# Transformer block: sparse attention, pooling mix, gated merge, MLP with seven-product blocking

A Trainium2 kernel in Tile, and a series of changes to it. Each change is traced through the code, then its result is given.

The kernel streams weight columns into `raw` tiles, splits each fp32 tile into a high and a low `float32r` part, and multiplies with three products per pair on the PE. The attention and pooling branches are merged into `GB`. Then `w_out` and the MLP run as two-by-two block products with seven multiplications (`A11`, `S1`, `S3`, `S2`, `A12`, `A22`, `S4`), most of whose weight sums are built in DRAM tiles of `sums` by a copy and an accumulating DMA. Generators in `side` are advanced by `step_side()` between matmuls, so that evacuations, sums and splits are emitted among the PE work. Accesses to the same bytes are ordered as the code emits them, and `until` holds an emission back until a flag such as `formed` or `done` is set.

## The inputs

The reference program's inputs, by name, type and shape:

~~~text
x: float32 [1, 512, 1024]
norm_mix: float32 [1, 1024]
w_in: float32 [1, 1024, 4400]
w_pool: float32 [1, 4, 128, 128]
pool_scale: float32 [1, 512]
pe_k: float32 [1, 32, 64]
pe_v: float32 [1, 32, 64]
w_ck1: float32 [1, 2048, 256]
w_ck2: float32 [1, 256, 64]
w_cv1: float32 [1, 2048, 256]
w_cv2: float32 [1, 256, 64]
w_proj_pool: float32 [1, 512, 1024]
w_proj_nsa: float32 [1, 1024, 1024]
w_out: float32 [1, 1024, 1024]
norm_mlp: float32 [1, 1024]
w_ff1: float32 [1, 1024, 4096]
w_ff2: float32 [1, 4096, 1024]
norm_final: float32 [1024]
~~~

## The kernel

This version passes the check below. Parts that the changes do not touch are left out, as marked.

~~~python
from collections import deque
from contextlib import ExitStack, nullcontext
import numpy as np
import concourse.bacc as bacc
import concourse.bass as bass
import concourse.tile as tile
from concourse import mybir
from concourse._compat import with_exitstack
from concourse.bass_utils import run_bass_kernel_spmd
from concourse.masks import make_identity
F32 = mybir.dt.float32
FR = mybir.dt.float32r
AF = mybir.ActivationFunctionType
ALU = mybir.AluOpType
AX = mybir.AxisListType
D = 1024
S = 512
DFF = 4096
NH = 16
NPAIR = NH // 2
DH = 64
NT = S // 128
S_BANKS, T_BANKS, F_BANKS = 3, 2, 2
LAG, PLAG = 5, 2
P_BUFS, PT_BUFS = 6, 3
CMP_AT = 4
BIG = 1e30
EPS = 1e-6
C_COS, C_SIN, C_MASK, C_COSC, C_SINC, C_RC, C_VAL, C_CM = 0, 512, 1024, 1536, 1568, 1600, 1616, 1620
N_CST = 1620 + 128
# ... lines 31 to 35 left out
    def tables(pos):
        ang = (inv[p % (DH // 2)][:, None] * pos.astype(np.float32)[None, :]).astype(np.float32)
        return np.cos(ang).astype(np.float32), (np.sin(ang).astype(np.float32) * sign)
# ... lines 39 to 51 left out
def trunk(ctx: ExitStack, tc: tile.TileContext, A, out):
    nc = tc.nc
    PE, ACT, DVE, POOL = nc.tensor, nc.scalar, nc.vector, nc.gpsimd
    PSUM = bass.MemoryType.PSUM
    def pool(name, **kw):
        return tc.tile_pool(name=name, bufs=1, reuse_waits="tile", **kw)
# ... lines 58 to 65 left out
    ident = cp.tile([128, 128], F32, name="ident")
    eps_t = cp.tile([128, 1], F32, name="eps_t")
    R1 = cp.tile([128, 8, S], FR, name="R1")
    R2 = cp.tile([128, 8, S], FR, name="R2")
    MA = cp.tile([128, 8, S], F32, name="MA")
    GB = cp.tile([128, 8, S], F32, name="GB")
    GBf = GB.rearrange("p j t -> p (j t)")
    WL, LD = [], []
    RAW = 4
    def add_w(key, ap):
        WL.append((key, len(LD)))
        LD.append(ap)
    def cols(w, c0, n=128):
        return w[:, c0:c0 + n].rearrange("(k p) c -> p k c", p=128)
    def add_cols(key, w, c0):
        add_w(key, [(cols(w, c0), 0)])
# ... lines 82 to 99 left out
    IN_COLS = {"ck": 1536, "cv": 1664, "ks": 1792, "kw": 2048}
    P1 = ("ck ks u0 wk0 wk1 u1 wk2 u2 kw wk3 cv u3 V0 V1 V2 wv0 q0 wv1 ga0 wv2 wpool q1 wv3 ga1 q5 "
          "ga2 q2 pp0 q6 pp1 q7 pp2 q3 pp3 q4").split()
    FILL2 = "gb0 gb1 gb2 ga3 gb3 ga4 gb4 ga5 gb5 ga6 gb6 ga7 gb7".split()
    EARLY_GA = sum(k[:2] == "ga" for k in P1)
    for k in P1 + FILL2:
        add_key(k)
    for j in range(8):
        add_cols(f"pn{j}", w_pn, 128 * j)
    MLP0 = len(LD)
    LAST = 3
    FIRST = ("A11", "A12"), ("S1", "S3", "S2"), ("A22", "S4")
    IN_TURN = ("A11", "S3", "S1", "S2", "A12", "A22", "S4")
    OUT_TURN = ("A11", "A11", "S1", "S1", "S3", "A12", "S3", "A12", "A22", "A22", "S2", "S4", "S2", "S4")
    LAST_TURN = ("A11", "S1", "S3", "S2", "A12", "A22", "S4")
    dp = ctx.enter_context(tc.tile_pool(name="sums", bufs=1, space=bass.MemoryType.DRAM))
    jobs, late = [], []
    def quarters(layer, c, g):
        if layer == 2:
            w, c = (w_o, 0) if c == "o" else (w_f2, c)
            return {f"{i + 1}{j + 1}": w[1024 * c + 512 * j + 256 * g:1024 * c + 512 * j + 256 * g + 256,
                                            512 * i:512 * i + 512].rearrange("(k p) c -> p k c", p=128)
                    for i in range(2) for j in range(2)}
        o = 1024 * c + 512 * g
        return {f"{i + 1}{j + 1}": w_f1[512 * j:512 * j + 512, o + 256 * i:o + 256 * i + 256].rearrange(
            "(k p) c -> p k c", p=128) for i in range(2) for j in range(2)}
    def add_group(layer, c, g):
        q = quarters(layer, c, g)
        of = {"A" + k: v for k, v in q.items()}
        final = c in (LAST, "o") and layer == 2
        for o in ("S1", "S3", "S2", "S4")[:4 if final else 4 - layer]:
            of[o] = dp.tile(list(q["11"].shape), F32, name=f"{o}_{layer}{c}{g}")
        jobs.append((of["S1"], q["21"], q["22"]))
        jobs.append((of["S3"], q["11"], q["21"]))
        if late:
            jobs.append(late.pop())
        if layer == 1:
            late.append((of["S2"], of["S1"], q["11"]))
        if final:
            jobs.append((of["S2"], of["S3"], q["22"]))
            jobs.append((of["S4"], of["S2"], q["12"]))
        return of
    SUM_OF, PLUS = {}, {}
    SUMS = {"S2": "S4", "A12": "S4"}, {"S3": "S2", "A22": "S2", "S2": "S4"}
    def add_turn(layer, c, of, turn):
        for g, o in turn:
            key = f"{o}{layer}{c}{g}"
            to = SUMS[layer - 1].get(o) if "S4" not in of[g] else None
            if to:
                SUM_OF[key] = f"{to}{layer}{c}{g}"
            if layer == 2 and "S4" not in of[g] and o == "S4":
                PLUS[len(WL)] = len(LD)
                LD.append([(of[g]["A12"], 0)])
            if o not in of[g]:
                WL.append((key, key))
                continue
            WL.append((key, len(LD)))
            LD.append([(of[g][o], 0)])
    of = [add_group(2, "o", g) for g in range(2)]
    add_turn(2, "o", of, [(g, o) for o in LAST_TURN for g in range(2)])
    for c in range(4):
        of = [add_group(1, c, g) for g in range(2)]
        if c == 0:
            turn = [(g, o) for os in FIRST[:1] for o in os for g in range(2)]
            turn += [(g, o) for os in FIRST[1:] for g in range(2) for o in os]
        else:
            turn = [(g, o) for g in range(2) for o in IN_TURN]
        add_turn(1, c, of, turn)
        of = [add_group(2, c, g) for g in range(2)]
        seen = {}
        turn = []
        for o in OUT_TURN if c < LAST else [o for o in LAST_TURN for g in range(2)]:
            g = seen.get(o, 0)
            seen[o] = g + 1
            turn.append((g, o))
        add_turn(2, c, of, turn)
    dest = {}
    raws, hls = {}, {}
# ... lines 178 to 180 left out
    def emit_load():
        i = st["load"]
        if i >= len(LD):
            return False
        segs = LD[i]
# ... lines 186 to 188 left out
        if not by_name() or st["kept"] < RAW:
            st["kept"] += by_name()
            t = wp.tile([128, 1024], F32, tag="raw", bufs=RAW, name=f"raw{i}")
# ... lines 192 to 198 left out
            began = nc.sync.dma_start(v[:, :, o:o + s.shape[2]], s)
        raws[i] = (t, a, b)
        for _ in range(sums_after(i)):
            make_sum(began)
        if i >= len(P1) + len(FILL2) + 4 and (len(begun) > 2 or begun and st["sums"] == len(jobs)):
            add_sum()
        return True
    def sums_after(i):
        if i < len(P1) + len(FILL2):
            return 2 * (i >= len(P1) + 3)
        return i % 2 if i < MLP0 else i % 3 == 0
    def by_name():
        return st["load"] >= MLP0
    def give_back(*tiles):
        spare.extend(tiles)
        while spare and by_name() and emit_load():
            pass
    def make_sum(load):
        if st["sums"] < len(jobs):
            to, q, _ = jobs[st["sums"]]
            while any(q is jobs[n][0] for n in begun):
                add_sum()
            with tc.issue_after(load.ins):
# ... lines 222 to 224 left out
    def add_sum(behind=None):
        to, _, q = jobs[begun.popleft()]
        with tc.issue_after(behind.ins) if behind else nullcontext():
            POOL.dma_start(to, q, accum_op=ALU.add)
    part = {}
    mode = {"pool": False, "first": POOL}
    def slot_of(i):
        if st["kept"]:
            if st["pairs"] < 2:
                st["pairs"] += 1
                slots_hl.append([wp.tile([128, 1024], FR, tag=f"w{e}", bufs=2, name=f"w{e}{i}") for e in "hl"])
# ... lines 236 to 238 left out
        return [wp.tile([128, 1024], FR, tag=f"w{e}", bufs=2, name=f"w{e}{i}") for e in "hl"]
    def group_steps(i):
        key, at = WL[i]
        if i in PLUS:
            while st["load"] <= PLUS[i]:
                assert emit_load()
            t = raws.pop(PLUS[i])[0]
# ... lines 246 to 250 left out
        else:
            while st["load"] <= at:
                assert emit_load()
            t = raws.pop(at)[0]
# ... lines 255 to 270 left out
    def emit_prep_half():
        i = st["prep"]
        if i >= len(WL):
            return
        if WL[i][0][0] in "AS":
# ... lines 276 to 282 left out
        if "h" not in part:
            while st["load"] <= at:
                assert emit_load()
            if WL[i][0] in dest:
                h, l = dest[WL[i][0]][:2]
            else:
                h, l = slot_of(i)
            part.update(h=h, l=l, half=0)
        h, l = part["h"], part["l"]
        t, a, b = raws[at]
        n = a * b
        cut = (a // 2) * b
        sl = slice(0, cut) if part["half"] == 0 else slice(cut, n)
        if sl.stop > sl.start:
            if mode["first"] is POOL:
                POOL.tensor_scalar(h[:, sl], t[:, sl], 1.0, 1.0, op0=ALU.mult, op1=ALU.mult)
            else:
                ACT.activation(h[:, sl], t[:, sl], AF.Copy)
            eng = POOL if mode["first"] or part["half"] and mode["pool"] else DVE
            eng.tensor_tensor(l[:, sl], t[:, sl], h[:, sl].bitcast(F32), op=ALU.subtract)
        if part["half"] == 0:
            part["half"] = 1
# ... lines 305 to 307 left out
        raws.pop(at)
        if st["load"] > RAW + MLP0:
            give_back(t)
        else:
# ... lines 312 to 315 left out
    def ahead():
        i = st["prep"]
        if i >= len(WL) or i > st["use"] + 3:
            return
        if st["kept"] and WL[i][0] not in dest:
            if sum(WL[j][0] not in dest for j in range(st["use"] - 1 - st["hold"], i)) < max(2, len(slots_hl)):
                emit_prep_half()
            return
# ... lines 324 to 327 left out
    def use(key):
        i = st["use"]
        st["use"] += 1
        assert WL[i][0] == key, (WL[i][0], key)
        while st["prep"] <= i:
            emit_prep_half()
        return hls.pop(i)
    def mms(ps, prods, first=True, last=True):
        n = len(prods)
        for j, (a, b) in enumerate(prods):
            PE.matmul(ps, a, b, start=first and j == 0, stop=last and j == n - 1, skip_group_check=True)
    def split_products(aH, aL, bH, bL):
        return [(aH, bH), (aH, bL), (aL, bH)]
    def pieces(ps, prods, k=4):
        n = len(prods)
        step = (n + k - 1) // k
        for s in range(0, n, step):
# ... lines 345 to 349 left out
    def step_side():
        for _ in range(len(side)):
            g = side.popleft()
            try:
# ... lines 354 to 357 left out
    def drain_side():
        while side:
            step_side()
    def run(gen):
        for _ in gen:
            step_side()
# ... lines 364 to 366 left out
    def fm_products(wH, wL, xT, sub=0, nk=8, tok=slice(0, S)):
        prods = []
        for k in range(nk):
            prods += split_products(wH[:, k, 128 * sub:128 * sub + 128], wL[:, k, 128 * sub:128 * sub + 128],
                                    xT[0][:, k, tok], xT[1][:, k, tok])
        return prods
    def fm_halves(keys, psp, posts, tag, xT):
        ws, ps = [], []
        for h in range(2):
            tok = slice(256 * h, 256 * h + 256)
            for i, k in enumerate(keys):
                if h == 0:
                    ws.append(use(k))
                    ps.append(psp.tile([128, S], F32, tag=tag[0], bufs=tag[1], name="psF"))
# ... lines 381 to 394 left out
    def fm(key, psp, post, xT=hT, sub=0, nk=8, bank=None):
        wH, wL = use(key) if isinstance(key, str) else key
        tag, bufs = bank or ("F", f_banks[0])
        ps = psp.tile([128, S], F32, tag=tag, bufs=bufs, name="psF")
# ... lines 399 to 403 left out
    def bcast(v, n):
        return bass.AP(tensor=v.tensor, offset=v.offset, ap=[[0, 128], [1, n]])
    POOL.memset(eps_t, EPS)
    tick = cp.tile([128, 1], F32, name="tick")
# ... lines 408 to 410 left out
    oT = op.tile([128, 8, S], F32, name="oT")
# ... lines 412 to 414 left out
    cst = ap.tile([128, N_CST], F32, name="cst")
    KH = [ap.tile([128, 4, 2, 128], FR, name=f"KH{g}") for g in range(2)]
    KL = [ap.tile([128, 4, 2, 128], FR, name=f"KL{g}") for g in range(2)]
    VV = ap.tile([128, 4, 2, 2, 128], FR, name="VV")
    GT = ap.tile([128, NT, 48], F32, name="GT")
    KC = [ap.tile([128, 64], FR, name=f"KC{g}") for g in range(2)]
    VC = [[ap.tile([128, 128], FR, name=f"VC{g}{o}") for o in range(2)] for g in range(2)]
    PC = ap.tile([128, NT, 2, 64], FR, name="PC")
# ... lines 423 to 428 left out
    grow = p0.tile([1, D], F32, name="grow")
    ones = p0.tile([1, 128], F32, name="ones")
    xt = [p0.tile([128, D], F32, name=f"x{i}") for i in range(NT)]
# ... lines 432 to 447 left out
    identR = cp.tile([128, 128], FR, name="identR")
    POOL.memset(ones, 1.0)
    psg = [ps1.tile([128, 512], F32, tag="M", bufs=2, name="psM") for _ in range(2)]
    for h in range(2):
        PE.matmul(psg[h], ones, grow[:, 512 * h:512 * h + 512], start=True, stop=True)
    def behind(made):
        return tc.issue_after(made.ins)
    rr = [p0.tile([128, 4], F32, name=f"r{i}") for i in range(NT)]
    trs = {}
    def sums0(i, shared=False):
        junk = p0.tile([128, D], F32, tag="junk", bufs=1, name="junk")
# ... lines 459 to 470 left out
    def turn0(i):
        trs[i] = []
        for a in range(2):
            pt = ps1.tile([128, 4, 128], F32, tag="V", bufs=4, name="psTr")
            for k in range(4):
                PE.transpose(pt[:, k, :], xt[i][:, 512 * a + 128 * k:512 * a + 128 * k + 128], ident)
            trs[i].append(pt)
# ... lines 478 to 527 left out
    turning = []
    def rope(ps, scale, done, out=None):
        assert not turning
        turning.append(1)
# ... lines 532 to 547 left out
    def k_done(br):
        def done(k):
            for _ in range(2 * br):
                yield
# ... lines 552 to 561 left out
    Q = {}
    Q_BUFS = 4
    def split_q(p, q, gap=0):
        t = ap.tile([128, 2, S], FR, tag="Q", bufs=Q_BUFS, name="Q")
# ... lines 566 to 574 left out
    def turned_q(p):
        if p < Q_BUFS:
            return lambda q: split_q(p, q)
        return lambda q: ()
    def place_of(p):
        return None if p < Q_BUFS else oT[:, p, :]
    def later_q(p):
        yield from split_q(p, oT[:, p, :], 2)
    with ExitStack() as c1:
        p1 = c1.enter_context(pool("p1"))
        rope_tiles = [p1.tile([128, S], F32, name=n) for n in ("rx", "rs")]
# ... lines 586 to 591 left out
        pec = p1.tile([128, 36], F32, name="pec")
        wkt = [p1.tile([128, 1024], FR, name=f"wkt{e}") for e in range(2)]
# ... lines 594 to 596 left out
        def cmp_first(kv):
            def post(ps):
                kc = GBf[:, 0:1024].rearrange("p (g t) -> p g t", g=2)
                for g in range(2):
                    ACT.activation(kc[0:64, g, :], ps[64 * g:64 * g + 64, :], AF.Copy)
                    ACT.activation(kc[64:128, g, 0:S - 1], ps[64 * g:64 * g + 64, 1:S], AF.Copy)
                a = GBf[:, 1024:2048].rearrange("p (j n) -> p j n", j=16)
                POOL.memset(a[:, :, 31:64:32], 0.0)
                o = 0 if kv == "k" else 16
                for g in range(2):
                    v = bass.AP(tensor=kc.tensor, offset=kc[:, g, :].offset,
                                ap=[list(kc.ap[0]), [2, 16], [16, 31]])
                    DVE.tensor_tensor(a[:, :, 32 * g:32 * g + 31], v,
                                      pec[:, o:o + 16, None].to_broadcast([128, 16, 31]), op=ALU.add)
                t = p1.tile([128, 16, 128], FR, tag="cA", bufs=1, name="cA")
                DVE.tensor_copy(t[:, :, 0:64], a)
                DVE.tensor_tensor(t[:, :, 64:128], a, t[:, :, 0:64].bitcast(F32), op=ALU.subtract)
                cA[kv] = t
# ... lines 615 to 617 left out
        def cmp_mlp1(kv, i):
            if i == 0:
                cps[kv] = ps1.tile([128, 256], F32, tag="V", bufs=4, name="psC1")
# ... lines 621 to 631 left out
        def cmp_rest(kv, ps):
# ... lines 633 to 653 left out
            pt = ps1.tile([128, 2, 64], F32, tag="M", bufs=2, name="psM")
            for i in range(2):
                PE.transpose(pt[:, i, :], b[:, 128 * i:128 * i + 128], ident[0:64, 0:64])
            gt = p1.tile([128, 2, 64], F32, tag="cg", bufs=2, name="cg")
# ... lines 658 to 660 left out
            pm = ps1.tile([128, 2, 64], F32, tag="M", bufs=2, name="psM")
            if kv == "k":
# ... lines 663 to 667 left out
                kk = p1.tile([128, 2, 64], F32, name="kk")
# ... lines 669 to 690 left out
        wpl = [p1.tile([128, 4, 128], FR, name=f"wpl{e}") for e in range(2)]
# ... lines 692 to 694 left out
        yd = [p1.tile([128, 4, S], FR, name=f"yd{e}") for e in range(2)]
        mixing = []
        def pool_mix(g):
            def post(ps):
                w = 2 << g
                assert not mixing
                mixing.append(g)
                u = oTf[:, 528 * (g % 2):528 * (g % 2) + 528]
                DVE.memset(u[:, 0:16], 0.0)
                ACT.activation(u[:, 16:], ps, AF.Copy)
                yield
                cur = u
                sh = 1
                while sh < w:
                    nx = GBf[:, 2560 + 528 * (sh % 3 - 1):2560 + 528 * (sh % 3)]
                    DVE.tensor_tensor(nx[:, sh:], cur[:, sh:], cur[:, 0:16 + S - sh], op=ALU.add)
                    cur = nx
                    sh *= 2
                    yield
                d = GBf[:, 2048:2560]
                DVE.scalar_tensor_tensor(d, cur[:, 16:], 1.0 / w, u[:, 16:], op0=ALU.mult, op1=ALU.subtract)
                yield
                DVE.tensor_tensor(d[:, 0:w], cur[:, 16:16 + w], cst[:, C_RC:C_RC + w], op=ALU.mult)
                DVE.tensor_tensor(d[:, 0:w], d[:, 0:w], u[:, 16:16 + w], op=ALU.subtract)
                ACT.activation(yd[0][:, g, :], d, AF.Copy)
                DVE.tensor_tensor(yd[1][:, g, :], d, yd[0][:, g, :].bitcast(F32), op=ALU.subtract)
                mixing.clear()
            return post
        def project_v():
            psv = [ps1.tile([128, 304], F32, tag="V", bufs=4, name=f"psV{i}") for i in range(NT)]
# ... lines 725 to 744 left out
        def pool_out(g):
            ps = ps1.tile([128, S], F32, tag="M", bufs=2, name="psM")
# ... lines 747 to 752 left out
        pr = ps1.tile([128, 36], F32, tag="M", bufs=2, name="psM")
# ... lines 754 to 776 left out
                def post(ps, j=i):
                    ACT.activation(MA[:, j, :], ps, AF.Tanh, scale=0.5)
# ... lines 779 to 783 left out
                    def post(ps, j=2 * i + e):
                        if j < EARLY_GA:
                            DVE.scalar_tensor_tensor(MA[:, j, :], MA[:, j, :], 1.0, ps, op0=ALU.add, op1=ALU.mult)
                        else:
                            ACT.activation(MA[:, j, :], ps, AF.Copy)
# ... lines 789 to 793 left out
    OT = hT
    def merge(j, ps):
        DVE.scalar_tensor_tensor(GB[:, j, :], GB[:, j, :], 1.0, ps, op0=ALU.add, op1=ALU.mult)
        DVE.tensor_tensor(GB[:, j, :], GB[:, j, :], MA[:, j, :], op=ALU.add)
    with ExitStack() as c2:
        p2 = c2.enter_context(pool("p2"))
        ps2 = c2.enter_context(pool("ps2", space=PSUM))
        def fill2():
            for k in FILL2:
                i = int(k[-1])
                def post(ps, i=i, a=k[1] == "a"):
                    if not a:
                        ACT.activation(GB[:, i, :], ps, AF.Tanh, scale=0.5)
                        return
                    ACT.activation(ps, ps, AF.Tanh, scale=0.5)
                    DVE.scalar_tensor_tensor(MA[:, i, :], ps, 1.0, MA[:, i, :], op0=ALU.add, op1=ALU.mult)
# ... lines 810 to 813 left out
            early[0] = use("pn0") + (ps2.tile([128, S], F32, tag="F", bufs=F_BANKS, name="psF"),)
# ... lines 815 to 830 left out
        def proj_k(w, k):
            mms(w[2], split_products(w[0][:, k, :], w[1][:, k, :], OT[0][:, k, :], OT[1][:, k, :]),
                first=k == 0, last=k == 7)
# ... lines 834 to 837 left out
        def fill(n=1):
            for _ in range(n):
                if next(filler, True):
                    return False
                fdone[0] += 1
            return True
        PTc = {}
        def cmp_scores(p):
            g = p // 4
            ps = ps2.tile([128, NT, 2, 64], F32, tag="S", bufs=S_BANKS, name="psC")
# ... lines 848 to 851 left out
            w = p2.tile([128, NT, 2, 64], F32, tag="cw", bufs=1, name="cw")
            s8 = p2.tile([128, 3, 8], F32, tag="c8", bufs=1, name="c8")
# ... lines 854 to 878 left out
            pt = ps2.tile([128, S], F32, tag="S", bufs=S_BANKS, name="psT")
# ... lines 880 to 882 left out
            t = p2.tile([128, S], FR, tag="pc", bufs=1, name="pc")
# ... lines 884 to 896 left out
        PT = {}
        O = {}
        def score_pe(i):
# ... lines 900 to 902 left out
            ps = ps2.tile([128, S], F32, tag="S", bufs=S_BANKS, name="psS")
# ... lines 904 to 911 left out
        def blocks(i):
            p, half, br, qb, h = slots[i]
            nb = qb + 1
            if half == 0:
                return [(b, 128 * nb * b, nb) for b in range(2)]
            return [(br, 0, nb)]
        def smax(i):
            p, half, br, qb, h = slots[i]
            ps = live[i]
            if h == 0:
                shared[0] = p2.tile([128, 3, 4], F32, tag="sm", bufs=4, name="sm")
            b0 = h * len(blocks(i))
            sm = shared[0][:, :, b0:b0 + len(blocks(i))]
            P = p2.tile([128, S], F32, tag="P", bufs=P_BUFS, name="P")
# ... lines 926 to 943 left out
        def invert(i):
            n = 2 * len(blocks(i))
            DVE.reciprocal(shared[0][:, 2, 0:n], shared[0][:, 1, 0:n])
# ... lines 947 to 957 left out
        def pt_tile(i):
            p, half, br, qb, h = slots[i]
            key = (p, br, qb)
            if key not in PT:
                PT[key] = [p2.tile([128, 4, 2, 128], FR, tag=f"PT{e}", bufs=PT_BUFS, name="PT") for e in range(2)]
            return PT[key]
        def turn_pe(i):
# ... lines 965 to 967 left out
            pt = ps2.tile([128, S], F32, tag="T", bufs=T_BANKS, name="psT")
# ... lines 969 to 971 left out
        def turn_views(i):
            h = slots[i][4]
            pt, n = live[i]
            tH, tL = pt_tile(i)
            return pt[:, 0:128 * n].rearrange("p (a c) -> p a c", c=128), tH[:, 0:n, h, :], tL[:, 0:n, h, :]
        def turn_hi(i):
            src, dH, dL = turn_views(i)
            ACT.activation(dH, src, AF.Copy)
        def turn_lo(i):
            src, dH, dL = turn_views(i)
            DVE.tensor_tensor(dL, src, dH.bitcast(F32), op=ALU.subtract)
            live.pop(i)
        def pv(i):
            p, half, br, qb, h = slots[i]
            g = p // 4
            if (p, half) not in O:
                O[p, half] = [ps2.tile([128, 2, 2, 128], F32, tag="O", bufs=1, name="psO"), 2 if half == 0 else 4]
# ... lines 989 to 1002 left out
        def o_evac(p, half):
            ps = O.pop((p, half))[0]
            t = p2.tile([64, 2, 2, 128], F32, tag="ot", bufs=1, name="ot")
# ... lines 1006 to 1020 left out
        for i in range(n + LAG + PLAG):
# ... lines 1022 to 1040 left out
            if 0 <= i - 2 < n:
                last = weight(i - 2)
            if i % 4 == 3 and len(begun) > 1:
                add_sum(last)
            if 0 <= t < n:
                turn_lo(t)
            step_side()
            want = done0 + (total - done0) * (i + 1) // (n + LAG + PLAG)
            while fdone[0] < want and fill():
                pass
            if i < 5:
# ... lines 1052 to 1059 left out
        early[1] = use("pn1") + (ps2.tile([128, S], F32, tag="F", bufs=F_BANKS, name="psF"),)
# ... lines 1061 to 1072 left out
    XX = p3.tile([128, NT, D], F32, name="x1")
    X1 = [XX[:, t, :] for t in range(NT)]
    sq = p3.tile([128, NT, 8], F32, name="sq")
    for t in range(NT):
        nc.sync.dma_start(X1[t], x_d[128 * t:128 * t + 128, :])
    def bank():
        return ps3.tile([128, S], F32, tag="B", bufs=8, name="psB")
    def fm3(key, post, xT):
        wH, wL = use(key)
        ps = bank()
        for _ in pieces(ps, fm_products(wH, wL, xT)):
            step_side()
        post(ps)
    p4 = ctx.enter_context(pool("p4"))
    MAf = MA.rearrange("p j t -> p (j t)")
    def quarter(f, i):
        return f[:, 1024 * i:1024 * i + 1024].rearrange("p (k t) -> p k t", k=4)
    XQ = {b: quarter(MAf, i) for i, b in enumerate(("11", "12", "21", "22"))}
    XT = quarter(GBf, 0)
    turned = [0]
    Rf = [R.rearrange("p j t -> p (j t)") for R in (R1, R2)]
    XB = {b: [quarter(f, i) for f in Rf] for i, b in enumerate(("11", "21", "22", "T1"))}
    slots_hl.insert(0, [p4.tile([128, 1024], FR, name=f"w3{e}") for e in "hl"])
    give_back(p4.tile([128, 1024], F32, name="raw5"))
    def square_sum(t, h, first=0):
        junk = p4.tile([128, 512], F32, tag="junk", bufs=1, name="junk")
        e = int(h != first)
        ACT.activation(junk, X1[t][:, 512 * h:512 * h + 512], AF.Square, accum_out=sq[:, t, e:e + 1])
        if e == 0:
            DVE.tensor_scalar(sq[:, t, 2:3], sq[:, t, 0:1], 1.0 / D, EPS, op0=ALU.mult, op1=ALU.add)
    def normed(t, out_t):
        ACT.activation(sq[:, t, 3:4], sq[:, t, 1:2], AF.Sqrt, bias=sq[:, t, 2:3], scale=1.0 / D)
        DVE.reciprocal(sq[:, t, 4:5], sq[:, t, 3:4])
        for h in range(2):
            c = slice(512 * h, 512 * h + 512)
            DVE.scalar_tensor_tensor(out_t[:, c], X1[t][:, c], sq[:, t, 4:5], gB[:, c], op0=ALU.mult, op1=ALU.mult)
    def until(ready):
        while not ready():
            assert side
            step_side()
    def pair(f, i):
        return f[:, 512 * i:512 * i + 512]
    class Wide:
        def __init__(self, c, ready, B, banks=None):
            self.c, self.ready, self.B, self.banks = c, ready, B, banks
            self.U = [pair(MAf, 4 + f) for f in range(2)]
            self.ps, self.done, self.seen = {}, set(), {}
        X = {"A11": ("a", "11"), "S1": ("d", "T1"), "A12": ("a", "21"), "S2": ("b", "T2"), "S4": ("d", "22"),
             "S3": ("c", "T3"), "A22": ("c", "T4")}
        AFTER = {"A12": "A11", "S4": "S1", "A22": "S3"}
        def pe(self, o):
            name, y = self.X[o]
            part = self.seen.get(o, 0)
            self.seen[o] = part + 1
            fresh = o not in self.AFTER
            if part == 0:
                until(lambda: self.ready(y) and (fresh or self.AFTER[o] in self.done))
                if fresh:
                    self.ps[name] = self.banks[name] if self.banks else [bank() for _ in range(2)]
            w, n = use(f"{o}2{self.c}{part}"), 0
            for f in range(2):
                for k in range(2):
                    for u, v in ((0, 0), (0, 1), (1, 0)):
                        PE.matmul(self.ps[name][f], self.B[y][u][:, 2 * part + k, 128 * f:128 * f + 128], w[v][:, k, :],
                                  start=fresh and part == 0 and k == u == v == 0, stop=part == 1 and k == 1 and u == 1,
                                  skip_group_check=True)
                        n += 1
                        if n % 3 == 0:
                            ahead()
                            step_side()
            if part == 1:
                side.append(self.take(o, self.ps[name]))
        def by_tile(self, o, post):
            name, y = self.X[o]
            until(lambda: self.ready(y) and self.AFTER[o] in self.done)
            w = [use(f"{o}2{self.c}{part}") for part in range(2)]
            st["hold"] = 1
            for f in range(2):
                for k in range(4):
                    for u, v in ((0, 0), (0, 1), (1, 0)):
                        PE.matmul(self.ps[name][f], self.B[y][u][:, k, 128 * f:128 * f + 128], w[k // 2][v][:, k % 2, :],
                                  start=False, stop=k == 3 and u == 1, skip_group_check=True)
                    if f and k == 1:
                        st["hold"] = 0
                    ahead()
                    step_side()
                self.add(o, f, self.ps[name][f])
                post(f)
            self.done.add(o)
        def add(self, o, f, ps):
            i, j = {"A12": (0, 0), "S4": (0, 1), "A22": (1, 0)}.get(o, (1, 1))
            x = XX[:, 2 * j + f, 512 * i:512 * i + 512]
            DVE.tensor_tensor(x, x, ps, op=ALU.subtract if i else ALU.add)
        def take(self, o, ps):
            yield
            if o == "A12" and self.c == LAST:
                for _ in range(5):
                    yield
            for f in range(2):
                if o in ("A11", "S2"):
                    if o == "A11" and self.c in (0, "o"):
                        ACT.activation(self.U[f], ps[f], AF.Copy)
                    else:
                        DVE.tensor_tensor(self.U[f], self.U[f], ps[f], op=ALU.add if o == "A11" else ALU.subtract)
                else:
                    self.add(o, f, ps[f])
            self.done.add(o)
        def fold(self, gap):
            for i, j in ((1, 1), (0, 1), (1, 0)):
                for f in range(2):
                    x = XX[:, 2 * j + f, 512 * i:512 * i + 512]
                    DVE.tensor_tensor(x, x, self.U[f], op=ALU.subtract if i else ALU.add)
                    for _ in range(gap):
                        yield
    with ExitStack() as c3:
        q3 = c3.enter_context(pool("q3"))
        gB = q3.tile([128, D], F32, name="gB1")
        nc.sync.dma_start(gB, bcast(A["norm_mlp"][0], D))
        def operand(name, *shape):
            return [q3.tile([128, *shape, 4, 256], FR, name=name + e) for e in "HL"]
        MB = {b: operand("m" + b) for b in ("11", "T1", "T3")}
        M2, MT = operand("m2", 2), operand("mT", 2)
        for i in range(2):
            MB[("21", "22")[i]] = [m[:, i] for m in M2]
            MB[("T4", "T2")[i]] = [m[:, i] for m in MT]
        formed = set()
        def two(x):
            return x.rearrange("p (h t) -> p h t", h=2)
        def split(x, hi, lo):
            ACT.activation(hi, x, AF.Copy, scale=0.5)
            DVE.scalar_tensor_tensor(lo, x, 0.5, hi.bitcast(F32), op0=ALU.mult, op1=ALU.subtract)
        def split_m(j):
            x, n = GB[:, j, :], j % 4
            if j < 4:
                split(x[:, 0:256], *(m[:, n, :] for m in MB["11"]))
                DVE.tensor_tensor(x[:, 0:256], x[:, 0:256], x[:, 256:], op=ALU.subtract)
                return
            split(two(x), *(m[:, :, n, :] for m in M2))
            y = GB[:, n, :]
            DVE.tensor_tensor(y[:, 256:], x[:, 256:], y[:, 256:], op=ALU.subtract)
            DVE.tensor_tensor(x[:, 256:], x[:, 256:], y[:, 0:256], op=ALU.add)
            DVE.tensor_tensor(x[:, 0:256], x[:, 256:], x[:, 0:256], op=ALU.subtract)
        def split_t(j):
            x, n = GB[:, j, :], j % 4
            if j < 4:
                split(x[:, 0:256], *(m[:, n, :] for m in MB["T1"]))
                return
            split(GB[:, n, 256:], *(m[:, n, :] for m in MB["T3"]))
            split(two(x), *(m[:, :, n, :] for m in MT))
        def rest():
            yield
            split_m(7)
            yield
            split_t(6)
            yield
            split_t(7)
            formed.update(MB)
        for j in range(2, 8):
            def post(ps, j=j):
                merge(j, ps)
                for n in (0, 1) if j == 2 else (j - 1,):
                    split_m(n)
                if j > 2:
                    split_t(j - 3)
                if j == 7:
                    split_t(5)
            fm3(f"pn{j}", post, OT)
        formed.update(("11", "T1"))
        side.append(rest())
        banks = {}
        for name in "bacd":
            banks[name] = [bank() for _ in range(2)]
        wo = Wide("o", lambda b: b in formed, MB, banks)
        def to_fm(t, h):
            xs = q3.tile([128, D], F32, tag="xs", bufs=2, name="xs")
            square_sum(t, h, 1 - h)
            normed(t, xs)
            for _ in range(6):
                yield
            th, sl = t // 2, slice(128 * (t % 2), 128 * (t % 2) + 128)
            for a in range(2):
                pt = bank()
                for k in range(4):
                    PE.transpose(pt[:, 128 * k:128 * k + 128], xs[:, 512 * a + 128 * k:512 * a + 128 * k + 128], ident)
                src = pt[:, :].rearrange("p (k c) -> p k c", k=4)
                b = f"{a + 1}{th + 1}"
                if b != "12":
                    ACT.activation(XB[b][0][:, :, sl], src, AF.Copy)
                ACT.activation(XQ[b][:, :, sl], src, AF.Copy)
                if b != "12":
                    DVE.tensor_tensor(XB[b][1][:, :, sl], src, XB[b][0][:, :, sl].bitcast(F32), op=ALU.subtract)
                yield
            if th == 0:
                return
            for o, d, x, y in (("T1", XT, XQ["11"], XQ["12"]), ("T3", XQ["12"], XQ["22"], XQ["12"]),
                               ("T2", XQ["11"], XQ["22"], XT), ("T4", XQ["21"], XQ["11"], XQ["21"])):
                DVE.tensor_tensor(d[:, :, sl], x[:, :, sl], y[:, :, sl], op=ALU.add if o == "T2" else ALU.subtract)
                ACT.activation(XB[o][0][:, :, sl], d[:, :, sl], AF.Copy)
                yield
                DVE.tensor_tensor(XB[o][1][:, :, sl], d[:, :, sl], XB[o][0][:, :, sl].bitcast(F32), op=ALU.subtract)
            turned[0] += t == 3
        def summed():
            while "S2" not in wo.done:
                yield
            yield from wo.fold(1)
            for t in (2, 3):
                square_sum(t, 1, 1)
                yield
            while "A12" not in wo.done:
                yield
            for t in (0, 1):
                square_sum(t, 0)
                yield
        def begin(t, h):
            g = to_fm(t, h)
            next(g)
            side.append(g)
        side.append(summed())
        for o in LAST_TURN[:-2]:
            for g in range(2):
                wo.pe(o)
        wo.by_tile("A22", lambda f: begin(f, 1))
        wo.by_tile("S4", lambda f: begin(2 + f, 0))
    a4 = ctx.enter_context(pool("a4"))
    for b in ("T2", "T3", "T4"):
        XB[b] = [a4.tile([128, 4, 256], FR, name=f"x{b}{e}") for e in "HL"]
    YB = {b: [a4.tile([128, 4, 256], FR, name=f"y{b}{e}") for e in "HL"]
          for b in ("11", "21", "22", "T1", "T2", "T3", "T4")}
    YF = {"11": quarter(GBf, 0), "12": quarter(GBf, 1), "21": quarter(GBf, 2), "22": quarter(MAf, 1)}
    def product(ps, key, first, mm):
        w, n = use(key), 0
        for f in range(2):
# ... lines 1305 to 1312 left out
    class Group:
        def __init__(self, c, g, Y):
            self.c, self.g, self.Y = c, g, Y
            self.s = pair(GBf, 6 + g)
            self.u2, self.u3, self.c21 = pair(MAf, 6 + g), pair(MAf, 0), pair(MAf, 1)
            self.ps, self.done = {}, set()
        def pe(self, o):
            key = f"{o}1{self.c}{self.g}"
            until(lambda: o not in self.NEEDS or self.NEEDS[o] in self.done)
            if not self.done:
                side.append(self.main())
            name, x, *at = self.X[o]
            def mm(out, w, f, k, u, v, **kw):
                PE.matmul(out, w[u][:, k, 128 * f:128 * f + 128], XB[x][v][:, k, :], **kw)
            if not at:
                self.ps[name] = bank()
            product(self.ps[name], key, not at, mm)
            if at:
                side.append(self.last(name, *at))
            self.done.add(o)
        NEEDS = {"A12": "s", "A22": "u3", "S4": "u2"}
        X = {"A11": ("a", "11"), "S2": ("b", "T2"), "S3": ("c", "T3"), "S1": ("d", "T1"),
             "A12": ("a", "21", 0, 0), "A22": ("c", "T4", 1, 0), "S4": ("d", "22", 0, 1)}
        def main(self):
            while "A11" not in self.done:
                yield
            ACT.activation(self.s, self.ps["a"], AF.Copy)
            self.done.add("s")
            while not {"S1", "S2", "S3"} <= self.done:
                yield
            yield
            DVE.tensor_tensor(self.u2, self.s, self.ps["b"], op=ALU.subtract)
            DVE.tensor_tensor(self.u3, self.ps["c"], self.u2, op=ALU.add)
            self.done.add("u3")
            yield
            DVE.tensor_tensor(self.u3, self.ps["d"], self.u3, op=ALU.add)
            self.done.add("u2")
            yield from self.Y.act(self.u3, self.g, 1, 1)
        def last(self, name, f, th):
            yield
            if name == "a":
                yield from self.Y.act(self.ps["a"], self.g, f, th)
                return
            to = {"c": self.c21, "d": self.u2}[name]
            DVE.tensor_tensor(to, self.ps[name], self.u2, op=ALU.add)
            yield from self.Y.act(to, self.g, f, th)
    def halves(x, f):
        return x[:, 2 * f:2 * f + 2, :]
    class Hidden:
        def __init__(self):
            self.here = set()
            for f in range(2):
                side.append(self.sums(f))
        def split(self, b, f, src):
            hi, lo = (halves(x, f) for x in YB[b])
            ACT.activation(hi, src, AF.Copy)
            yield
            yield
            DVE.tensor_tensor(lo, src, hi.bitcast(F32), op=ALU.subtract)
            self.here.add((b, f))
        def act(self, src, g, f, th):
# ... lines 1374 to 1378 left out
            if b != "12":
                yield from self.split(b, f, r)
            self.here.add((b, f))
        def ready(self, b):
            return (b, 0) in self.here and (b, 1) in self.here
        def sums(self, f):
            f11, f12, f21, f22 = (halves(YF[b], f) for b in ("11", "12", "21", "22"))
            while not {("11", f), ("12", f)} <= self.here:
                yield
            DVE.tensor_tensor(f11, f11, f12, op=ALU.subtract)
            yield
            yield from self.split("T1", f, f11)
            while ("22", f) not in self.here:
                yield
            DVE.tensor_tensor(f12, f22, f12, op=ALU.subtract)
            yield
            DVE.tensor_tensor(f22, f22, f11, op=ALU.add)
            yield
            side.append(self.split("T3", f, f12))
            while ("21", f) not in self.here:
                yield
            DVE.tensor_tensor(f21, f22, f21, op=ALU.subtract)
            yield
            yield from self.split("T2", f, f22)
            yield from self.split("T4", f, f21)
    mode["pool"] = False
    for c in range(4):
        Y = Hidden()
        gs = [Group(c, g, Y) for g in range(2)]
        if c == 0:
            for o in FIRST[0]:
                for g in gs:
                    g.pe(o)
            while not turned[0]:
                step_side()
            for os in FIRST[1:]:
                for g in gs:
                    for o in os:
                        g.pe(o)
        else:
            for g in gs:
                for o in IN_TURN:
                    g.pe(o)
        wide = Wide(c, Y.ready, YB)
        if c < LAST:
            for o in OUT_TURN:
                wide.pe(o)
    def out_of(t):
        return MA[:, 2 * t:2 * t + 2, :].rearrange("p j c -> p (j c)")
    gB = GBf[:, 0:D]
    def gained(t, h):
        c = slice(512 * h, 512 * h + 512)
        POOL.tensor_tensor(out_of(t)[:, c], X1[t][:, c], gB[:, c], op=ALU.mult)
    def root(t):
        ACT.activation(sq[:, t, 3:4], sq[:, t, 1:2], AF.Sqrt, bias=sq[:, t, 2:3], scale=1.0 / D)
        DVE.reciprocal(sq[:, t, 4:5], sq[:, t, 3:4])
    def ending():
        while "S2" not in wide.done:
            yield
        yield from wide.fold(1)
        x = X1[3][:, 0:512]
        DVE.tensor_tensor(x, x, wide.ps["d"][1], op=ALU.add)
        for t in (2, 3):
            square_sum(t, 1, 1)
            yield
        while "A12" not in wide.done:
            yield
        for t in (0, 1):
# ... lines 1447 to 1470 left out
    for f in range(2):
# ... lines 1472 to 1474 left out
        for c in range(0, 512, n):
# ... lines 1476 to 1492 left out
            junk = p4.tile([128, 512], F32, tag="junk", bufs=1, name="junk")
# ... lines 1494 to 1505 left out
NAMES = ["x", "norm_mix", "w_in", "w_pool", "pool_scale", "pe_k", "pe_v", "w_ck1", "w_ck2", "w_cv1", "w_cv2",
         "w_proj_pool", "w_proj_nsa", "w_out", "norm_mlp", "w_ff1", "w_ff2", "norm_final"]
def kernel(**inputs):
# ... lines 1509 to 1511 left out
    A = {n: nc.dram_tensor(n, v.shape, mybir.dt.from_np(v.dtype), kind="ExternalInput").ap()
         for n, v in arrays.items()}
    out = nc.dram_tensor("out_0_dram", (1, S, D), F32, kind="ExternalOutput").ap()
# ... lines 1515 to 1520 left out
~~~

## The check

Each version is built for the chip and then run in the instruction-level simulator with its race detector on. The run must end, and the outputs must be finite and agree with the reference within bounds. A version can fail by a data race (a PSUM bank conflict among them), a semaphore race, a deadlock, NaN or inf, wrong values, a read of memory that it has not written, or a refusal by the build. The simulator fills memory that was never written with NaN and refuses most reads of bytes that still belong to an earlier tile. Tile gives a tile its slot at its first write; tiles of one tag take their slots in the order in which the code first writes them, while other ready work may be reordered; a deadlock over slots is found when the kernel is built.

## Change 1, to the kernel above

~~~diff
--- before.py
+++ after.py
@@ -205,8 +205,8 @@
         return True
     def sums_after(i):
         if i < len(P1) + len(FILL2):
-            return 2 * (i >= len(P1) + 3)
-        return i % 2 if i < MLP0 else i % 3 == 0
+            return (i >= len(P1) + 3) + (i >= len(P1) + 10)
+        return 1 + (i < MLP0 - 3) if i < MLP0 else i % 3 == 0
     def by_name():
         return st["load"] >= MLP0
     def give_back(*tiles):
~~~

The change alters `sums_after`, so that `make_sum` runs once or twice per load from the fourth load after `P1` to the last of `FILL2` and once or twice per load of the `pn` columns. Two things are to be checked: whether every tile of `sums` has its copy and its accumulate issued before `emit_load` issues the load that reads it, and whether each job that starts from another sum still follows the `add_sum` that completes it.

`jobs` has 52 entries: 8 for `"o"`, 10 for each of chunks 0 to 2, 14 for chunk 3. With one load per key, as `sums_after` counts, `MLP0` is 56. Loads 38 to 47 start 7 + 6 jobs and loads 48 to 55 start 10 + 3, so jobs 0 to 25 are begun before load 56. When job 22 is begun, `begun` has been popped at least through job 18, and from load 52 each load pops one while more than two wait, so jobs 0 to 22 are complete there. `"o"` and layer 1 of chunk 0 need none above 15, layer 2 of chunk 0 none above 17.

Afterwards job 26 + m starts at load 57 + 3m, and job 24 + m is complete by then. Chunk 1 ends at job 27 (load 66, first read at 95), chunk 2 at job 37 (96 against 119), chunk 3 at job 51, the last, whose copy pops job 50 and which is popped in its own load (132 against 143).

`add_group` appends a source sum before the job that copies it, and `late` only delays the copier. `while any(q is jobs[n][0] for n in begun):` emits the source's `add_sum` before that copy, whatever number `sums_after` returns.

Verdict: it passes the check.

Result: the version passed the check.

## Change 2, on top of change 1

~~~diff
--- before.py
+++ after.py
@@ -111,6 +111,7 @@
     FIRST = ("A11", "A12"), ("S1", "S3", "S2"), ("A22", "S4")
     IN_TURN = ("A11", "S3", "S1", "S2", "A12", "A22", "S4")
     OUT_TURN = ("A11", "A11", "S1", "S1", "S3", "A12", "S3", "A12", "A22", "A22", "S2", "S4", "S2", "S4")
+    WO_TURN = ("A11", "S3", "A12", "S2", "A22", "S1", "S4")
     LAST_TURN = ("A11", "S1", "S3", "S2", "A12", "A22", "S4")
     dp = ctx.enter_context(tc.tile_pool(name="sums", bufs=1, space=bass.MemoryType.DRAM))
     jobs, late = [], []
@@ -156,7 +157,7 @@
             WL.append((key, len(LD)))
             LD.append([(of[g][o], 0)])
     of = [add_group(2, "o", g) for g in range(2)]
-    add_turn(2, "o", of, [(g, o) for o in LAST_TURN for g in range(2)])
+    add_turn(2, "o", of, [(g, o) for o in WO_TURN for g in range(2)])
     for c in range(4):
         of = [add_group(1, c, g) for g in range(2)]
         if c == 0:
@@ -1177,8 +1178,8 @@
                 else:
                     self.add(o, f, ps[f])
             self.done.add(o)
-        def fold(self, gap):
-            for i, j in ((1, 1), (0, 1), (1, 0)):
+        def fold(self, gap, parts=((1, 1), (0, 1), (1, 0))):
+            for i, j in parts:
                 for f in range(2):
                     x = XX[:, 2 * j + f, 512 * i:512 * i + 512]
                     DVE.tensor_tensor(x, x, self.U[f], op=ALU.subtract if i else ALU.add)
@@ -1221,11 +1222,9 @@
             split(two(x), *(m[:, :, n, :] for m in MT))
         def rest():
             yield
-            split_m(7)
-            yield
-            split_t(6)
-            yield
-            split_t(7)
+            for j in (5, 6, 7):
+                split_t(j)
+                yield
             formed.update(MB)
         for j in range(2, 8):
             def post(ps, j=j):
@@ -1235,12 +1234,12 @@
                 if j > 2:
                     split_t(j - 3)
                 if j == 7:
-                    split_t(5)
+                    split_m(7)
             fm3(f"pn{j}", post, OT)
-        formed.update(("11", "T1"))
+        formed.update(("11", "21", "22", "T1", "T3"))
         side.append(rest())
         banks = {}
-        for name in "bacd":
+        for name in "abcd":
             banks[name] = [bank() for _ in range(2)]
         wo = Wide("o", lambda b: b in formed, MB, banks)
         def to_fm(t, h):
@@ -1266,32 +1265,42 @@
                 return
             for o, d, x, y in (("T1", XT, XQ["11"], XQ["12"]), ("T3", XQ["12"], XQ["22"], XQ["12"]),
                                ("T2", XQ["11"], XQ["22"], XT), ("T4", XQ["21"], XQ["11"], XQ["21"])):
-                DVE.tensor_tensor(d[:, :, sl], x[:, :, sl], y[:, :, sl], op=ALU.add if o == "T2" else ALU.subtract)
+                POOL.tensor_tensor(d[:, :, sl], x[:, :, sl], y[:, :, sl], op=ALU.add if o == "T2" else ALU.subtract)
+                yield
                 ACT.activation(XB[o][0][:, :, sl], d[:, :, sl], AF.Copy)
                 yield
                 DVE.tensor_tensor(XB[o][1][:, :, sl], d[:, :, sl], XB[o][0][:, :, sl].bitcast(F32), op=ALU.subtract)
             turned[0] += t == 3
+        squared = set()
         def summed():
+            while "A12" not in wo.done:
+                yield
+            for t in (0, 1):
+                square_sum(t, 0)
+                yield
             while "S2" not in wo.done:
                 yield
-            yield from wo.fold(1)
+            yield from wo.fold(0, ((1, 0),))
+            squared.update((0, 1))
+            yield
+            yield from wo.fold(1, ((1, 1), (0, 1)))
+            while "S1" not in wo.done:
+                yield
             for t in (2, 3):
                 square_sum(t, 1, 1)
-                yield
-            while "A12" not in wo.done:
-                yield
-            for t in (0, 1):
-                square_sum(t, 0)
-                yield
+            squared.update((2, 3))
         def begin(t, h):
+            until(lambda: t in squared)
             g = to_fm(t, h)
             next(g)
             side.append(g)
         side.append(summed())
-        for o in LAST_TURN[:-2]:
+        for o in WO_TURN[:4]:
             for g in range(2):
                 wo.pe(o)
         wo.by_tile("A22", lambda f: begin(f, 1))
+        for g in range(2):
+            wo.pe("S1")
         wo.by_tile("S4", lambda f: begin(2 + f, 0))
     a4 = ctx.enter_context(pool("a4"))
     for b in ("T2", "T3", "T4"):
~~~

The change reorders the `w_out` products by `WO_TURN`, marks more of `MB` as formed before `rest()`, moves some sums to `POOL`, and makes `begin` wait on `squared`. Two things are to be checked: whether all of `T3` is written by `split_t` before the `S3` matmuls read it, and whether `fold` reads `U` for the last time before `to_fm` writes `XQ["21"]` over it.

`split_t(j)` with `j` from 4 to 7 writes slice `j % 4` of `T3`. The `post` of `pn7` calls `split_t(4)`. `rest()` yields once, then runs `split_t(5)`, `split_t(6)` and `split_t(7)` on its second, third and fourth resumptions. `WO_TURN` opens with `A11`: two `pe` calls of 12 matmuls, with `step_side()` after every third, make 8 steps. The last slice is emitted in the fourth and the first `S3` matmul after the eighth, so the early `"T3"` in `formed` lets no read through.

`U` is `pair(MAf, 4 + f)`, columns 2048 to 3071, which are also `XQ["21"]`. `begin` passes its `until` only after `squared.update((0, 1))`. Block (1, 0) is folded by then, and four sums that read `U` remain, one per resumption of `summed()`. `next(g)` stops at the first of six yields, so `to_fm` writes `XQ["11"]` on its sixth later resumption and `XQ["21"]` on its seventh. Each step resumes both generators once. The last read of `U` is emitted by the fourth step, the write in the seventh.

Verdict: it passes the check.

Result: the version passed the check.

## Change 3, on top of change 2

~~~diff
--- before.py
+++ after.py
@@ -1208,17 +1208,17 @@
                 split(x[:, 0:256], *(m[:, n, :] for m in MB["11"]))
                 DVE.tensor_tensor(x[:, 0:256], x[:, 0:256], x[:, 256:], op=ALU.subtract)
                 return
+            y = GB[:, n, 256:]
+            DVE.tensor_tensor(y, x[:, 256:], y, op=ALU.subtract)
             split(two(x), *(m[:, :, n, :] for m in M2))
-            y = GB[:, n, :]
-            DVE.tensor_tensor(y[:, 256:], x[:, 256:], y[:, 256:], op=ALU.subtract)
-            DVE.tensor_tensor(x[:, 256:], x[:, 256:], y[:, 0:256], op=ALU.add)
-            DVE.tensor_tensor(x[:, 0:256], x[:, 256:], x[:, 0:256], op=ALU.subtract)
+            split(y, *(m[:, n, :] for m in MB["T3"]))
         def split_t(j):
             x, n = GB[:, j, :], j % 4
             if j < 4:
                 split(x[:, 0:256], *(m[:, n, :] for m in MB["T1"]))
                 return
-            split(GB[:, n, 256:], *(m[:, n, :] for m in MB["T3"]))
+            DVE.tensor_tensor(x[:, 256:], x[:, 256:], GB[:, n, 0:256], op=ALU.add)
+            DVE.tensor_tensor(x[:, 0:256], x[:, 256:], x[:, 0:256], op=ALU.subtract)
             split(two(x), *(m[:, :, n, :] for m in MT))
         def rest():
             yield
~~~

The change moves the split into `T3` from `split_t` to `split_m`, and moves the add and subtract that form the operands of `MT` from `split_m` to `split_t`. Two things are to be checked: whether `M2` is split from `x` before `split_t` overwrites `x`, and whether `GB[:, n, 0:256]` and `GB[:, n, 256:]` hold the intended values when each is read.

`split_m(4)` is called in the `post` of `pn5`, `split_m(5)` in that of `pn6`, `split_m(6)` and `split_m(7)` in that of `pn7`. Each follows `merge(j, ps)` of its own column, and `split(two(x), ...)` into `M2` reads `x` as merged, since for `j` of 4 and more `split_m` now writes no part of `GB` but `y`. The first writer of `x` afterwards is `split_t(j)`: `split_t(4)` stands after `split_m(6)` in the `post` of `pn7`, and `split_t(5)` to `split_t(7)` run in `rest()`. Every `M2` split is emitted before its `x` is overwritten.

For `n` below 4, `split_m(n)` runs in the `post` of `pn2` to `pn4`. It leaves the difference of the halves in `GB[:, n, 0:256]` while `GB[:, n, 256:]` is still the merged value. `split_m(n + 4)` comes later and turns `GB[:, n, 256:]` into `x[:, 256:]` minus that half, which it splits into `T3` at once. `split_t(n)` only reads `GB[:, n, 0:256]`, so `split_t(n + 4)` adds the intact difference to the unmodified upper half. The subtraction then gives the `T4` operand from the unmodified lower half.

Verdict: it passes the check.

Result: the version passed the check.

## Change 4, on top of change 2

~~~diff
--- before.py
+++ after.py
@@ -1208,11 +1208,10 @@
                 split(x[:, 0:256], *(m[:, n, :] for m in MB["11"]))
                 DVE.tensor_tensor(x[:, 0:256], x[:, 0:256], x[:, 256:], op=ALU.subtract)
                 return
+            y = GB[:, n, 256:]
+            DVE.tensor_tensor(y, x[:, 256:], y, op=ALU.subtract)
             split(two(x), *(m[:, :, n, :] for m in M2))
-            y = GB[:, n, :]
-            DVE.tensor_tensor(y[:, 256:], x[:, 256:], y[:, 256:], op=ALU.subtract)
-            DVE.tensor_tensor(x[:, 256:], x[:, 256:], y[:, 0:256], op=ALU.add)
-            DVE.tensor_tensor(x[:, 0:256], x[:, 256:], x[:, 0:256], op=ALU.subtract)
+            split(y, *(m[:, n, :] for m in MB["T3"]))
         def split_t(j):
             x, n = GB[:, j, :], j % 4
             if j < 4:
@@ -1222,9 +1221,11 @@
             split(two(x), *(m[:, :, n, :] for m in MT))
         def rest():
             yield
-            for j in (5, 6, 7):
-                split_t(j)
-                yield
+            split_m(7)
+            yield
+            split_t(6)
+            yield
+            split_t(7)
             formed.update(MB)
         for j in range(2, 8):
             def post(ps, j=j):
~~~

The change makes `split_m` split `T3` and drops its add and subtract on `x`, and makes `rest()` call `split_m(7)`, `split_t(6)` and `split_t(7)`. Two things are to be checked: whether `x` holds the combinations meant for `T2` and `T4` when `split_t` splits it into `MT`, and whether `split_m` and `split_t` each run exactly once for every `j` from 4 to 7.

For `j` of 4 and more, `split_m` now ends with `split(y, *(m[:, n, :] for m in MB["T3"]))` and no longer writes `x`. `split_t` has no sum of its own, so its `split(two(x), *(m[:, :, n, :] for m in MT))` splits the same `x` that went into `M2`. That is one fault: wherever `MT` is written, it holds no `T2` or `T4` combination.

The calls for `j` of 4 and more are `split_m(4)` to `split_m(7)` and `split_t(4)` in the `post` functions, then `split_m(7)`, `split_t(6)` and `split_t(7)` in `rest()`. `split_m(7)` runs twice, which undoes its subtraction in `GB[:, 3, 256:]`. `split_t(5)` is never called, so slice 1 of both halves of `MT` has no writer. `formed.update(MB)` still marks `T2` as ready.

`WO_TURN` reaches `MT` first with `S2`. In part 0, `k` of 1 reads `self.B[y][u][:, 2 * part + k, ...]` at slice 1 of the high tile: bytes that this tile never wrote. The read is met during the run, before the wrong sums can reach an output.

Verdict: it reads memory that it has not written, or goes out of bounds.

Result: the version read memory that it had not written, or went out of bounds.

~~~text
RuntimeError: Attempt to read data for sbuf tensor mTH_4534 (id: 498) accessed memory that's potentially conflicting with
  - P_4267 (line 926, id: 466)
~~~

## Change 5, on top of change 1

~~~diff
--- before.py
+++ after.py
@@ -1275,13 +1275,13 @@
             while "S2" not in wo.done:
                 yield
             yield from wo.fold(1)
+            for t in (0, 1):
+                square_sum(t, 0)
+                yield
+            while "S1" not in wo.done:
+                yield
             for t in (2, 3):
                 square_sum(t, 1, 1)
-                yield
-            while "A12" not in wo.done:
-                yield
-            for t in (0, 1):
-                square_sum(t, 0)
                 yield
         def begin(t, h):
             g = to_fm(t, h)
~~~

The change reorders `summed()`: after `fold`, it squares half 0 of token tiles 0 and 1, then waits for `S1` and squares half 1 of tiles 2 and 3. Two things are to be checked: whether half 0 of `X1[0]` and `X1[1]` already includes the `A12` product when `square_sum` reads it, and whether `sq` is filled for each `t` before `normed` reads it.

`add` sends `A12` to block (0, 0), half 0 of `X1[0]` and `X1[1]`, and only `take("A12")` emits it. Count steps from the second `S2` `pe`, after which `take("S2")` joins `side`. Step 1 brings it to its `yield`, step 2 finishes it, and `summed()`, queued earlier, sees `S2` in step 3. `fold(1)` emits six sums, one per step, through step 8. Those are the 8 steps of `A12`'s two `pe` calls, and `take("A12")` is appended after them. Step 9 emits `square_sum(0, 0)` while `take("A12")` only reaches its `yield`. Step 10 emits `square_sum(1, 0)` first, since `summed()` stands ahead, and then the addition. Both squares read rows that lack the `A12` product.

`sq` is filled in time: `S1` is already done, tiles 2 and 3 follow in steps 11 and 12, and `begin(0, 1)` comes after step 12. For tiles 0 and 1, however, entries 0 and 2 hold the sum of the incomplete half, so `normed` scales those 256 tokens by a wrong root before the MLP.

Verdict: it gives wrong values.

Result: the version gave wrong values.

~~~text
output 0 (1, 512, 1024): relative error 3.676e-02 (under 2e-2 is asked for); farthest at (0, 35, 81): 1.3235160112380981 for 1.6455509662628174
~~~

## Change 6, on top of change 2

~~~diff
--- before.py
+++ after.py
@@ -1208,17 +1208,17 @@
                 split(x[:, 0:256], *(m[:, n, :] for m in MB["11"]))
                 DVE.tensor_tensor(x[:, 0:256], x[:, 0:256], x[:, 256:], op=ALU.subtract)
                 return
+            y = GB[:, n, 256:]
+            DVE.tensor_tensor(y, x[:, 256:], y, op=ALU.subtract)
             split(two(x), *(m[:, :, n, :] for m in M2))
-            y = GB[:, n, :]
-            DVE.tensor_tensor(y[:, 256:], x[:, 256:], y[:, 256:], op=ALU.subtract)
-            DVE.tensor_tensor(x[:, 256:], x[:, 256:], y[:, 0:256], op=ALU.add)
-            DVE.tensor_tensor(x[:, 0:256], x[:, 256:], x[:, 0:256], op=ALU.subtract)
+            split(y, *(m[:, n, :] for m in MB["T3"]))
         def split_t(j):
             x, n = GB[:, j, :], j % 4
             if j < 4:
                 split(x[:, 0:256], *(m[:, n, :] for m in MB["T1"]))
                 return
-            split(GB[:, n, 256:], *(m[:, n, :] for m in MB["T3"]))
+            DVE.tensor_tensor(x[:, 256:], x[:, 256:], GB[:, n, 0:256], op=ALU.add)
+            DVE.tensor_tensor(x[:, 0:256], x[:, 256:], x[:, 0:256], op=ALU.subtract)
             split(two(x), *(m[:, :, n, :] for m in MT))
         def rest():
             yield
@@ -1288,9 +1288,8 @@
                 yield
             for t in (2, 3):
                 square_sum(t, 1, 1)
-            squared.update((2, 3))
+                yield
         def begin(t, h):
-            until(lambda: t in squared)
             g = to_fm(t, h)
             next(g)
             side.append(g)
~~~

The change moves the `T3` split into `split_m` and the forming of `MT`'s operands into `split_t`, and removes the wait on `squared` from `begin`. Two things are to be checked: whether `summed()` has issued the `fold` and `square_sum` for tile `t` before `to_fm` reads `X1[t]` and `sq`, and whether `x` and `GB[:, n, 0:256]` hold the intended values at each split.

`take("A12")` adds on its second step, inside the 8 steps of `S2`, and `summed()` squares half 0 of tiles 0 and 1 in the next two. `take("S2")` is queued after those 8. `by_tile("A22", ...)` makes four steps before `post(0)`: the second finishes that take, the third folds block (1, 0) for both `f`, since the gap is 0, and `begin(0, 1)` comes after the fourth. The other four folds take the fourth step and the three after it. `by_tile("S4", ...)` first waits for `S1`; its first two steps square half 1 of tiles 2 and 3, and `begin(2, 0)` follows the fourth. Each `normed(t, xs)` thus reads filled entries of `sq`, and `add` precedes `post(f)`.

`split_m(0)` to `split_m(3)`, in the `post` of `pn2` to `pn4`, leave the difference in `GB[:, n, 0:256]`. `split_m(4)` to `split_m(7)`, in those of `pn5` to `pn7`, rewrite `GB[:, n, 256:]` for `T3` and split untouched `x` into `M2`. For `j` of 4 and more, `split_t(j)` is emitted after `split_m(j)`, and only then changes `x` and splits it into `MT`.

Verdict: it passes the check.

Result: the version passed the check.
